# A change to a kernel

A Trainium2 kernel in raw Bass. Each change is traced through the code before it is run; then its result is given, and at the end why.

## The inputs

From the reference program:

~~~python
D_MODEL = 1024
BATCH = 1
SEQ = 512
DEPTH = 2
DIFF_HEADS = 4
DIFF_HD = 64
DIFF_W = DIFF_HEADS * 2 * DIFF_HD
MLA_HEADS = 8
MLA_NOPE = 64
MLA_ROPE = 32
MLA_V = 64
MLA_QK = MLA_NOPE + MLA_ROPE
Q_LORA = 256
KV_LORA = 128
MLA_W = MLA_HEADS * MLA_V
ROPE_THETA = 10000.0
CONV_W = 512
CONV_K = 3
N_BRANCH = 3
PEER_HEADS = 8
N_KEYS = 128
N_EXPERTS = N_KEYS * N_KEYS
PEER_DQ = 256
PEER_DK = PEER_DQ // 2
K_SUB = 16
PEER_TOPK = 16
PEER_CHUNK = 128
PLE_DIM = 256
BLOCK_Q = 128
NORM_EPS = 1e-6
NEG_INF = -1e30
IN_SPLITS = (DIFF_W, DIFF_W, DIFF_W, Q_LORA, KV_LORA, MLA_ROPE, CONV_W, CONV_W, CONV_W, N_BRANCH * D_MODEL)
D_IN = 3 * DIFF_W + Q_LORA + KV_LORA + MLA_ROPE + 3 * CONV_W + N_BRANCH * D_MODEL
kernel_name = "hybrid_diffattn_mla_shortconv_peer"
_drawn_inputs = setup_inputs
def setup_inputs(seed: int = 0) -> dict:
    key = jax.random.key(seed)
    ks = jax.random.split(key, 30)
    L, D = DEPTH, D_MODEL
    def nrm(k, shape, scale):
        return jax.random.normal(k, shape, jnp.float32) * scale
    def gain(k, shape):
        return 1.0 + 0.05 * jax.random.normal(k, shape, jnp.float32)
    return {
        "x": nrm(ks[0], (BATCH, SEQ, D), 1.0),
        "p": nrm(ks[1], (DEPTH, BATCH, SEQ, PLE_DIM), 1.0),
        "g_mix": gain(ks[2], (L, D)),
        "w_in": nrm(ks[3], (L, D, D_IN), D ** -0.5),
        "g_diff_q": gain(ks[4], (L, DIFF_HD)),
        "g_diff_k": gain(ks[5], (L, DIFF_HD)),
        "lam_q1": nrm(ks[6], (L, DIFF_HD), 0.1),
        "lam_k1": nrm(ks[7], (L, DIFF_HD), 0.1),
        "lam_q2": nrm(ks[8], (L, DIFF_HD), 0.1),
        "lam_k2": nrm(ks[9], (L, DIFF_HD), 0.1),
        "g_diff_sub": gain(ks[10], (L, 2 * DIFF_HD)),
        "g_cq": gain(ks[11], (L, Q_LORA)),
        "w_uq": nrm(ks[12], (L, Q_LORA, MLA_HEADS * MLA_QK), Q_LORA ** -0.5),
        "g_ckv": gain(ks[13], (L, KV_LORA)),
        "w_ukv": nrm(ks[14], (L, KV_LORA, MLA_HEADS * (MLA_NOPE + MLA_V)), KV_LORA ** -0.5),
        "g_mla_q": gain(ks[15], (L, MLA_QK)),
        "g_mla_k": gain(ks[16], (L, MLA_QK)),
        "conv_w": nrm(ks[17], (L, CONV_K, CONV_W), CONV_K ** -0.5),
        "w_br_diff": nrm(ks[18], (L, DIFF_W, D), DIFF_W ** -0.5),
        "w_br_mla": nrm(ks[19], (L, MLA_W, D), MLA_W ** -0.5),
        "w_br_conv": nrm(ks[20], (L, CONV_W, D), CONV_W ** -0.5),
        "w_out": nrm(ks[21], (L, D, D), D ** -0.5),
        "g_ffn": gain(ks[22], (L, D)),
        "w_query": nrm(ks[23], (L, D, PEER_HEADS * PEER_DQ), D ** -0.5),
        "sub_keys": nrm(ks[24], (L, 2, PEER_HEADS, N_KEYS, PEER_DK), PEER_DK ** -0.5),
        "u_experts": nrm(ks[25], (L, N_EXPERTS, D), D ** -0.5),
        "v_experts": nrm(ks[26], (L, N_EXPERTS, D), PEER_HEADS ** -0.5),
        "g_ple": gain(ks[27], (L, D)),
        "w_ple_gate": nrm(ks[28], (L, D, D), D ** -0.5),
        "w_ple_proj": nrm(ks[29], (L, PLE_DIM, D), PLE_DIM ** -0.5),
    }
def setup_inputs(seed=0):
    import zlib
    import numpy as np
    out = dict(_drawn_inputs(seed))
    spreads = {}
    factors = {'g_cq': 3.529,
     'g_ckv': 2.713,
     'g_mla_q': 3.8,
     'g_mla_k': 3.265,
     'g_ple': 3.558,
     'lam_q2': 3.579}
    for name, (base, spread) in spreads.items():
        noise = np.random.default_rng([zlib.crc32(name.encode()), seed]).standard_normal(out[name].shape)
        drawn = base * np.exp(spread * noise) if base else spread * noise
        out[name] = __import__('jax').numpy.asarray(drawn.astype(out[name].dtype))
    for name, factor in factors.items():
        out[name] = (out[name] * factor).astype(out[name].dtype)
    return out
~~~

## The kernel

This version passes the check below. Parts that the changes do not touch are left out, as marked.

~~~python
from contextlib import ExitStack
import numpy as np
import concourse.bass as bass
from concourse import mybir
F32 = mybir.dt.float32
U32 = mybir.dt.uint32
ALU = mybir.AluOpType
ACT = mybir.ActivationFunctionType
AX = mybir.AxisListType.X
P = 128
D = 1024
SEQ = 512
DEPTH = 2
KT = D // P
HALF = 256
STEPS = DEPTH * SEQ // HALF
# ... lines 17 to 22 stand in the diff
LATENT = QL + KVL + MROPE
HEADS, TOPK = 8, 16
HP = 2 * HEADS
ROWS = HEADS * TOPK
CANDS = 4 * TOPK + (TOPK - 4) * 4
LAMBDA_INIT = [0.8 - 0.6 * float(np.exp(-0.3 * layer)) for layer in range(DEPTH)]
SLOPES = [2.0 ** (-8.0 * (h + 1) / DH) for h in range(DH)]
# ... lines 30 to 37 stand in the diff
    NCOL += COL_N[_name]
W_SLOTS = 3
PLE_TILES = [2048, 2048, 1024] * 2
MIX_TILES = [2048, 2048, 2048] * 6
DENSE_TILES = ([2048] * 6 + [2048] * 6 + [2048] * 2 + [1536, 1024] + MIX_TILES + [2048] * 4
               + [2048] * HEADS)
NT_PLE, NT_DENSE = len(PLE_TILES), len(DENSE_TILES)
COUNTS = {
    "ple_norm": (8, 3, 0, 4), "ple_out": (2, 0, 2, 2),
# ... lines 47 to 59 stand in the diff
        return (0, part == len(TOPK_OPS) - 1, 0, TOPK_OPS[part])
    return COUNTS[stage[0]]
ROWS_IN = {
    "ple_norm": 4, "ple_out": 6, "x_norm": 4, "qkv": 4.5, "latent": 4, "conv_c": 2.2, "conv_x": 2.2, "conv_b": 2.2, "taps": 1,
    "diff_sq": 1, "diff_norm": 1, "diff_turn": 1.5, "diff_scores": 0.8, "diff_flip": 0.8, "diff_pv": 0.4, "diff_sub": 2,
    "mla_norm": 5, "mla_up": 5, "mla_sums": 4, "mla_qk": 3, "mla_rope": 4, "mla_turn": 4, "mla_scores": 1, "mla_flip": 0.8,
    "mla_pv": 0.5, "mla_out": 1.5, "gate_a": 1.7, "gate_b": 1.7, "branch_first": 1.6, "branch_more": 1.6, "mix_turn": 2,
# ... lines 67 to 79 left out
        self.evacs, self.act, self.taken, self.dve = base
# ... lines 81 to 95 left out
def choice(d, t):
    return [("topk", d, t, part) for part in range(len(TOPK_OPS))]
# ... lines 98 to 101 left out
    return out
MIX_EARLY, MIX_LATE = [], [(0, 0), (0, 1), (0, 2), (1, 0), (1, 1), (1, 2)]
MIX_SHARED = [(n, br) for n, br in MIX_EARLY + MIX_LATE if br != 1]
def attention(kind, d, heads, between):
    out, n, between = [], 2 * heads, list(between)
# ... lines 107 to 118 stand in the diff
    done = step - 1
    if step == 0:
        out += choice(0, 1)
    if done >= 0:
        out += [("ple_norm", done)] + [("ple_out", done, n) for n in range(2)]
    d = step + 1
    if d < STEPS:
        out += [("x_norm", d), ("qkv", d, 0), ("qkv", d, 1), ("diff_sq", d), ("diff_norm", d), ("qkv", d, 2), ("diff_turn", d)]
        out += attention("diff", d, DH, [("conv_c", d, 0), ("conv_c", d, 1), ("conv_x", d, 0), ("conv_x", d, 1),
                                         ("conv_b", d, 0), ("conv_b", d, 1), ("taps", d), ("latent", d)])
        out += [("diff_sub", d, t) for t in range(2)]
# ... lines 130 to 169 left out
PLAN, WHERE, TILE_DONE = timeline()
# ... lines 171 to 184 left out
        self.number = number
# ... lines 186 to 196 left out
class Rows:
    def __init__(self):
        self.next = 0
    def take(self, n):
        rows = [Row(self.next + i) for i in range(n)]
        self.next += n
        return rows
def trunk(nc, a):
    ctx = ExitStack()
    with ctx:
        def sb(name, shape, dt=F32):
            return ctx.enter_context(nc.sbuf_tensor(name, shape, dt))
        def sem(name):
            return ctx.enter_context(nc.semaphore(name))
        x = sb("x", [P, 4, D])
        kept_diff_v = sb("kept_diff_v", [P, 2, 512])
        kept_diff_kT = sb("kept_diff_kT", [P, DH, HALF])
        kept_mla_kT = sb("kept_mla_kT", [P, MH, HALF])
        kept_mla_v = sb("kept_mla_v", [P, 2, 512])
        area_kv = sb("area_kv", [P, 3072])
        h_ffn = sb("h_ffn", [P, 2, D])
        ring = sb("ring", [P, RING, 2 * D])
        wt = sb("wt", [P, W_SLOTS, 2048])
        dist = sb("dist", [P, 512])
        mask = sb("mask", [P, 512])
# ... lines 222 to 228 stand in the diff
        pT = sb("pT", [P, 2, HALF])
        experts = sb("experts", [P, 2, 2, ROWS], U32)
        gate = sb("gate", [P, 2, 2, ROWS])
        dots = sb("dots", [P, ROWS])
# ... lines 233 to 239 stand in the diff
        area_h = sb("area_h", [P, 2048])
        area_b = sb("area_b", [P, 5120])
        area_e = sb("area_e", [P, 2048])
        area_f = sb("area_f", [P, 1024])
        area_y = sb("area_y", [P, 2, 512])
        area_t = sb("area_t", [P, 3072])
        rstd_ffn = sb("rstd_ffn", [P, 2])
        hT = area_h[:, :].rearrange("p (k t) -> p k t", k=KT)
# ... lines 248 to 251 left out
        diff_qT = area_b[:, 3072:4096].rearrange("p (h t) -> p h t", h=DH)
        mla_qT = area_b[:, 3072:5120].rearrange("p (h t) -> p h t", h=MH)
# ... lines 254 to 259 left out
        diff_prob = [area_e[:, 0:1024], area_e[:, 1024:2048], area_b[:, 2048:3072]]
        diff_prob = [b.rearrange("p (m k) -> p m k", m=2) for b in diff_prob]
        mla_prob = [area_e[:, 512 * b:512 * (b + 1)] for b in range(4)]
# ... lines 263 to 273 left out
        mla_kT = [kept_mla_kT[:, :, :], area_kv[:, 0:2048].rearrange("p (h k) -> p h k", h=MH)]
# ... lines 275 to 279 left out
        cand = area_t[:, 0:2048]
        top_v = area_t[:, 2048:2560].rearrange("p (t c k) -> p t c k", t=2, c=HP)
        top_i = area_t[:, 2560:3072].bitcast(U32).rearrange("p (t c k) -> p t c k", t=2, c=HP)
        ffn_row = area_f[:, :]
        sub_keys = [area_y[:, :, :].rearrange("p c n -> p (c n)"), area_f[:, :]]
        top_f = area_h[:, 512:768].rearrange("p (h c k) -> p h c k", h=HEADS, c=2)
        best_v = area_h[:, 768:896].rearrange("p (h k) -> p h k", h=HEADS)
        best_c = area_h[:, 896:1024].bitcast(U32).rearrange("p (h k) -> p h k", h=HEADS)
        part_u = area_h[:, 1024:1280].bitcast(U32).rearrange("p (c k) -> p c k", c=2)
        part_f = area_h[:, 1280:1536].rearrange("p (c h k) -> p c h k", c=2, h=HEADS)
        part_i = area_h[:, 1536:1792].rearrange("p (c k) -> p c k", c=2)
        exps = area_h[:, 1792:1920].rearrange("p (h k) -> p h k", h=HEADS)
        lam_in = area_b[:, 4096:4096 + 4 * DHD * DEPTH].rearrange("p (l c d) -> p l c d", l=DEPTH, c=4)
# ... lines 293 to 300 stand in the diff
        ps_act = ctx.enter_context(nc.psum_tensor("ps_act", [P, 3, 512], F32))
        ps_dve = ctx.enter_context(nc.psum_tensor("ps_dve", [P, 3, 512], F32))
        ps_sum = ctx.enter_context(nc.psum_tensor("ps_sum", [P, 2, 512], F32))
        consts_loaded = sem("consts_loaded")
# ... lines 305 to 316 left out
        taken = sem("taken")
        dve_ops = sem("dve_ops")
# ... lines 319 to 329 left out
        def col(name, layer, i=0):
            j = COL_AT[name] + i
            return cols[:, layer, j:j + 1]
# ... lines 333 to 335 left out
        def _(sp):
# ... lines 337 to 340 left out
            sp.dma_start(lam_in, a["lam"]).then_inc(consts_loaded, 16)
            sp.dma_start(mla_rows[:, :, :, :], a["mla_rows"]).then_inc(consts_loaded, 16)
# ... lines 343 to 354 left out
            for step in range(-1, STEPS + 1):
                done, d = step - 1, step + 1
                if done >= 0:
                    if done >= 1:
                        sp.wait_ge(for_dve, WHERE[("ple_out", done - 1, 1)].taken + 2)
# ... lines 360 to 370 left out
                if d < STEPS:
                    sp.wait_ge(evacs, WHERE[("mla_out", d, 1)].evacs + 1)
# ... lines 373 to 375 left out
                    sp.wait_ge(evacs, WHERE[("scores", d, HEADS - 1)].evacs + 2)
                    sp.dma_start(ffn_row, a["ffn_rows"][d // 2]).then_inc(row_loaded, 16)
                if done >= 2:
                    sp.wait_ge(dve_ops, WHERE[("ple_out", done, 1)].dve + 2)
# ... lines 380 to 383 left out
        def _(pool):
            pool.iota(dist[:, :], [[1, 512]], base=-384, channel_multiplier=-1,
                      allow_small_or_imprecise_dtypes=True).then_inc(consts_made, 1)
            pool.memset(mask[:, :], 0.0).then_inc(consts_made, 1)
# ... lines 388 to 408 left out
        def _(act):
            n_bank = 0
            n_evac = 0
            n_op = 0
            def evac(out, in_, func=ACT.Copy, scale=1.0, last=True):
                nonlocal n_bank, n_evac, n_op
                act.wait_ge(for_act, n_bank + 1)
                ins = act.activation(out, in_, func, scale=scale)
                if last:
                    n_bank += 1
                    n_evac += 1
                    ins.then_inc(evacs, 1)
                else:
                    n_op += 1
                    ins.then_inc(act_ops, 1)
            def bank(width=512):
                return ps_act[:, n_bank % 3, 0:width]
            def op(*args, **kw):
                nonlocal n_op
                act.activation(*args, **kw).then_inc(act_ops, 1)
                n_op += 1
            def square_sums(at, d):
# ... lines 431 to 435 left out
                act.wait_ge(dve_ops, at.dve + 1)
                op(root[:, 0:2], mean_sq[:, 0:2], ACT.Sqrt)
            def norm(at, d, gain):
                act.wait_ge(dve_ops, at.dve)
                act.wait_ge(taken, at.taken)
# ... lines 441 to 448 left out
            def ple_out(at, d, n):
                for t in range(2):
                    act.wait_ge(taken, at.taken)
# ... lines 452 to 463 left out
            def conv_c(at, d, i):
                act.wait_ge(act_ops, at.act)
                for c in range(2):
                    evac(conv_cT[:, 2 * i + c, :], bank(HALF))
            def conv_x(at, d, i):
                pass
            def conv_b(at, d, i):
                for c in range(2):
                    evac(conv_bT[:, 2 * i + c, :], bank(HALF))
            def taps(at, d):
                pass
            def diff_norm(at, d):
                act.wait_ge(dve_ops, at.dve + 1)
# ... lines 477 to 498 stand in the diff
                evac(ydT[:, :, t * P:(t + 1) * P], bank().rearrange("p (k t) -> p k t", k=4),
                     scale=dsub_gain[:, d // 2:d // 2 + 1])
            def mla_norm(at, d):
                act.wait_ge(evacs, at.evacs)
                for t in range(2):
                    for i, (lo, hi) in enumerate(((0, QL), (QL, QL + KVL))):
                        op(area_e[:, (2 * t + i) * 256:(2 * t + i) * 256 + hi - lo], latent[:, t, lo:hi], ACT.Square,
                           accum_out=ss[:, 2 * i + t:2 * i + t + 1])
                act.wait_ge(dve_ops, at.dve + 2)
# ... lines 508 to 511 left out
            def mla_up(at, d):
                for t in range(2):
                    row = qm[:, t, :, :].rearrange("p h d -> p (h d)")
                    evac(row[:, 0:512], bank())
                    evac(row[:, 512:768], bank(256))
                    for i in range(2):
                        part = bank().rearrange("p (h d) -> p h d", h=4)
                        evac(km[:, t, 4 * i:4 * i + 4, 0:MNOPE], part[:, :, 0:MNOPE], last=False)
                        evac(mla_v[d % 2][:, t, 256 * i:256 * (i + 1)].rearrange("p (h d) -> p h d", h=4),
                             part[:, :, MNOPE:MNOPE + MV])
            def mla_qk(at, d):
                act.wait_ge(dve_ops, at.dve)
# ... lines 524 to 536 stand in the diff
            def mla_pv(at, d, i):
                t, h = divmod(i, MH)
                act.wait_ge(dve_ops, WHERE[("mla_flip", d, i)].dve + 1)
                evac(area_y[:, t, h * MV:(h + 1) * MV], bank(MV), scale=inv[:, i % 4, 0:1])
            def mla_out(at, d, t):
                evac(ymT[:, :, t * P:(t + 1) * P], bank().rearrange("p (k t) -> p k t", k=4))
            def sigmoids(at, d, n, br, t):
                if (n, br) in MIX_SHARED[1:]:
                    n0, br0 = MIX_SHARED[MIX_SHARED.index((n, br)) - 1]
                    free = WHERE[("branch_more" if br0 else "branch_first", d, n0, br0)]
                    act.wait_ge(taken, free.taken + 2)
                    act.wait_ge(dve_ops, free.dve + (2 if br0 else 0))
# ... lines 549 to 563 left out
            def scores(at, d, i):
                act.wait_ge(act_ops, at.act)
                if i >= 4:
                    act.wait_ge(dve_ops, WHERE[("rank", d, i - 4)].dve + 20)
                else:
                    act.wait_ge(dve_ops, WHERE[("query", d, 0)].dve)
# ... lines 570 to 574 left out
            def topk(at, d, t, part):
                if part == len(TOPK_OPS) - 1:
                    act.wait_ge(dve_ops, at.dve + 1)
                    op(exps, exps, ACT.Exp)
            stage = dict(ple_norm=ple_norm, ple_out=ple_out, x_norm=x_norm, qkv=qkv, latent=latents, conv_c=conv_c,
                         conv_x=conv_x, conv_b=conv_b, taps=taps, diff_sq=nothing, diff_norm=diff_norm, diff_turn=diff_turn,
                         diff_scores=diff_scores, diff_flip=diff_flip, diff_pv=diff_pv, diff_sub=diff_sub, mla_norm=mla_norm,
                         mla_up=mla_up, mla_sums=nothing, mla_qk=mla_qk, mla_rope=nothing, mla_turn=mla_turn, mla_scores=mla_scores,
                         mla_flip=mla_flip, mla_pv=mla_pv, mla_out=mla_out, gate_a=gate_a, gate_b=gate_b, branch_first=nothing,
# ... lines 584 to 586 left out
            def serve(n):
                for row in rows.take(n):
                    j = slice(row.j, row.j + 1)
                    act.wait_ge(dots_ready, row.number + 1)
                    act.activation(dots[:, j], dots[:, j], ACT.Gelu).then_inc(gelu_ready, 1)
                    act.wait_ge(gelu_ready, row.number + 1)
                    act.activation(weight[:, j], dots[:, j], ACT.Copy, scale=gate[:, row.step % 2, row.tile, j])\
                        .then_inc(weight_ready, 1)
                    if row.by_pe:
                        act.wait_ge(weight_ready, row.number + 1)
# ... lines 597 to 602 left out
            act.activation(lam[:, :, 0:2], lam[:, :, 0:2], ACT.Exp).then_inc(consts_made, 1)
# ... lines 604 to 610 left out
        def _(dve):
            n_bank = 0
            n_op = 0
            def op(ins):
                nonlocal n_op
                ins.then_inc(dve_ops, 1)
                n_op += 1
            def take(ins):
                nonlocal n_bank
                ins.then_inc(taken, 1)
                n_bank += 1
            def bank(width=512):
                dve.wait_ge(for_dve, n_bank + 1)
                return ps_dve[:, n_bank % 3, 0:width]
            def link():
                dve.wait_ge(dve_ops, n_op)
            def mean(out, in_, n):
                op(dve.tensor_scalar(out, in_, 1.0 / n, EPS, ALU.mult, ALU.add))
            def norm(at, d, ffn):
                g0 = 2 * (d % 2)
                dve.wait_ge(taken, n_bank)
# ... lines 632 to 644 left out
            def ple_out(at, d, n):
# ... lines 646 to 650 left out
                dve.wait_ge(taken, n_bank)
# ... lines 652 to 658 left out
            def conv_x(at, d, i):
                dve.wait_ge(evacs, WHERE[("conv_c", d, 1)].evacs + 2)
# ... lines 661 to 663 left out
            def taps(at, d):
# ... lines 665 to 669 left out
                dve.wait_ge(taken, n_bank)
# ... lines 671 to 674 left out
                            op(dve.tensor_scalar(ycT[:, c, :], u, col("conv", d // 2, c), None, ALU.mult))
                        else:
                            op(dve.scalar_tensor_tensor(ycT[:, c, :], u, col("conv", d // 2, 4 * j + c), ycT[:, c, :],
                                                        ALU.mult, ALU.add))
                    link()
                dve.wait_ge(evacs, WHERE[("conv_b", d, 1)].evacs + 2)
# ... lines 681 to 689 left out
            def diff_norm(at, d):
# ... lines 691 to 694 left out
                op(dve.reciprocal(rstd[:, :], root))
                link()
                groups = flat.rearrange("p (g d) -> p g d", d=DHD)
                op(dve.tensor_tensor(groups, groups, rstd[:, :].unsqueeze(2).to_broadcast([P, 32, DHD]), ALU.mult))
            def window(m, d, t):
                g = 2 * (d % 2) + t
                return m[:, 384 - g * P:512]
            def diff_scores(at, d, i):
                t, h = divmod(i, DH)
                b, w = i % 3, (2 * (d % 2) + t + 1) * P
# ... lines 705 to 723 stand in the diff
                y = area_y[:, t, :]
                dve.wait_ge(evacs, at.evacs)
                link()
                op(dve.tensor_tensor(scratch[:, :], y, y, ALU.mult))
                link()
                op(dve.tensor_reduce(ss[:, 0:4], scratch[:, :].rearrange("p (g d) -> p g d", d=P), AX, ALU.add))
# ... lines 730 to 732 left out
                op(dve.reciprocal(rstd[:, 0:4], root[:, 0:4]))
# ... lines 734 to 736 left out
            def mla_norm(at, d):
# ... lines 738 to 747 left out
            kr = latent[:, :, QL + KVL:LATENT]
            q16 = area_b[:, 0:1536].rearrange("p (g d) -> p g d", d=MQK)
            k16 = area_b[:, 1536:3072].rearrange("p (g d) -> p g d", d=MQK)[:, :, 0:MNOPE]
            def mla_sums(at, d):
# ... lines 752 to 766 left out
                op(dve.tensor_reduce(ss_rope, kr2, AX, ALU.add))
                link()
                kss = ss[:, 16:32].rearrange("p (t h) -> p t h", t=2)
                op(dve.tensor_tensor(kss, kss, ss_rope.unsqueeze(2).to_broadcast([P, 2, MH]), ALU.add))
                link()
                mean(mean_sq, ss, MQK)
            def mla_qk(at, d):
                gq, gk = mla_rows[:, d // 2, 0, :], mla_rows[:, d // 2, 1, :]
                dve.wait_ge(act_ops, at.act + 1)
                op(dve.reciprocal(rstd[:, :], root))
                link()
# ... lines 778 to 786 stand in the diff
                krs = scratch[:, 64:128].rearrange("p (t d) -> p t d", t=2)
                cos, sin = rope_cos[:, g0:g0 + 2, :], rope_sin[:, g0:g0 + 2, :]
                hr = MROPE // 2
                op(dve.tensor_tensor(krs[:, :, 0:hr], kr[:, :, hr:MROPE], sin[:, :, 0:hr], ALU.mult))
                op(dve.tensor_tensor(krs[:, :, hr:MROPE], kr[:, :, 0:hr], sin[:, :, hr:MROPE], ALU.mult))
                link()
                op(dve.tensor_tensor(kr, kr, cos, ALU.mult))
                link()
                op(dve.tensor_tensor(kr, kr, krs, ALU.add))
# ... lines 796 to 807 left out
                for t in range(2):
                    xr = qm[:, t, :, MNOPE:MQK]
                    c = rope_cos[:, g0 + t, :].unsqueeze(1).to_broadcast([P, MH, MROPE])
                    op(dve.tensor_tensor(xr, xr, c, ALU.mult))
                link()
                for t in range(2):
                    xr = qm[:, t, :, MNOPE:MQK]
                    op(dve.tensor_tensor(xr, xr, turned[:, t, :, :], ALU.add))
            def mla_scores(at, d, i):
# ... lines 817 to 826 stand in the diff
                op(dve.reciprocal(inv[:, b, 0:1], total[:, b, 0:1]))
            def branch(at, d, n, br):
                g = mix_gates[1 + n if br == 1 else 0]
                for t in range(2):
                    dve.wait_ge(evacs, WHERE[("gate_b" if t else "gate_a", d, n, br)].evacs + 1)
                    to = mixed[:, t, n * 512:(n + 1) * 512] if br == 0 else g[:, t, :]
                    take(dve.tensor_tensor(to, bank(), g[:, t, :], ALU.mult))
                if br:
                    dve.wait_ge(taken, n_bank)
# ... lines 836 to 844 left out
            def rank(at, d, i):
# ... lines 846 to 848 left out
                for lo in (0, 8):
                    for values, v, n in lists:
                        op(dve.max(v[:, lo:lo + 8], values))
                    link()
                    for values, v, n in lists:
                        op(dve.max_index(n[:, lo:lo + 8], v[:, lo:lo + 8], values))
                    if lo == 0:
                        link()
                        for values, v, n in lists:
                            op(dve.match_replace(values, v[:, 0:8], values, LOWEST))
                        link()
# ... lines 860 to 866 stand in the diff
                    for lo, hi, js in ((0, 4, 16), (4, 16, 4)):
                        at0 = lo * 16
                        box = [P, HEADS, hi - lo, js]
                        op(dve.tensor_tensor(
# ... lines 871 to 877 stand in the diff
                    link()
                    for h in range(HEADS):
                        op(dve.max_index(best_c[:, h, 0:8], best_v[:, h, 0:8], lists[:, h, :]))
                elif part == 2:
                    for h in range(HEADS):
                        op(dve.match_replace(lists[:, h, :], best_v[:, h, 0:8], lists[:, h, :], LOWEST))
                    link()
                    for h in range(HEADS):
                        op(dve.max(best_v[:, h, 8:16], lists[:, h, :]))
                elif part == 3:
                    for h in range(HEADS):
                        op(dve.max_index(best_c[:, h, 8:16], best_v[:, h, 8:16], lists[:, h, :]))
                    link()
                    number = best_c.rearrange("p h k -> p (h k)")
                    place = part_f.rearrange("p c h k -> p c (h k)")
# ... lines 893 to 916 stand in the diff
                    op(dve.tensor_tensor(exps, best_v, best_v[:, :, 0:1].to_broadcast([P, HEADS, TOPK]),
                                         ALU.subtract))
                    dve.wait_ge(act_ops, at.act + 1)
                    op(dve.tensor_reduce(esum, exps, AX, ALU.add))
                    link()
                    op(dve.reciprocal(esum, esum))
                    link()
                    op(dve.tensor_tensor(gate[:, d % 2, t, :].rearrange("p (h k) -> p h k", h=HEADS), exps,
                                         esum.unsqueeze(2).to_broadcast([P, HEADS, TOPK]), ALU.mult))
            stage = dict(ple_norm=ple_norm, ple_out=ple_out, x_norm=x_norm, qkv=nothing, latent=nothing,
                         conv_c=nothing, conv_x=conv_x, conv_b=nothing, taps=taps, diff_sq=diff_sq, diff_norm=diff_norm,
                         diff_turn=nothing, diff_scores=diff_scores, diff_flip=diff_flip, diff_pv=nothing, diff_sub=diff_sub,
                         mla_norm=mla_norm, mla_up=nothing, mla_sums=mla_sums, mla_qk=mla_qk, mla_rope=mla_rope,
                         mla_turn=nothing,
                         mla_scores=mla_scores, mla_flip=mla_flip, mla_pv=nothing, mla_out=nothing, gate_a=nothing, gate_b=nothing,
# ... lines 932 to 936 left out
            def make_h(step):
                link()
                dve.wait_ge(taken, n_bank)
# ... lines 940 to 944 left out
            def dot(row):
# ... lines 946 to 949 left out
                dve.scalar_tensor_tensor(u, u, 1.0, h_ffn[:, row.tile, :], ALU.mult, ALU.mult,
                                         accum_out=dots[:, row.j:row.j + 1]).then_inc(dots_ready, 1)
            def add_row():
                row = waiting.pop(0)
                xs = x[:, 2 * (row.step % 2) + row.tile, :]
                dve.wait_ge(weight_ready, row.number + 1)
# ... lines 956 to 959 left out
            def add_sum():
                row = ended.pop(0)
                while waiting and waiting[0].number <= row.number:
                    add_row()
                xs = x[:, 2 * (row.step % 2) + row.tile, :]
                dve.wait_ge(pe_rows, PE_BEFORE[row.number + 1])
                dve.wait_ge(dve_rows, row.number + 1 - PE_BEFORE[row.number + 1])
                dve.tensor_tensor(xs, ps_sum[:, :, :].rearrange("p b n -> p (b n)"), xs, ALU.add).then_inc(sum_added, 1)
            def serve(n, last=False):
                if n and ended:
                    add_sum()
                for row in rows.take(n):
# ... lines 972 to 974 left out
                    if not row.by_pe:
                        waiting.append(row)
# ... lines 977 to 987 left out
            products = scratch[:, 0:4 * DHD].rearrange("p (l c d) -> p l c d", l=DEPTH, c=2)
            n_setup = 0
            def make(ins):
                nonlocal n_setup
                ins.then_inc(setup_done, 1)
                n_setup += 1
                dve.wait_ge(setup_done, n_setup)
            pairs = lam_in.rearrange("p l (c two) d -> p l c two d", two=2)
            for layer in range(DEPTH):
# ... lines 997 to 1003 stand in the diff
            dve.wait_ge(consts_made, 7)
            for layer in range(DEPTH):
                make(dve.tensor_tensor(lam[:, layer, 2:3], lam[:, layer, 1:2], lam[:, layer, 0:1], ALU.subtract))
                make(dve.tensor_scalar(lam[:, layer, 3:4], lam[:, layer, 2:3], LAMBDA_INIT[layer], None, ALU.subtract))
            for step, row, rest in PLAN:
# ... lines 1009 to 1011 left out
                for (name, d, *more), at, units in row:
                    assert (n_bank, n_op) == (at.taken, at.dve), (name, d, more, n_bank, n_op, at.taken, at.dve)
# ... lines 1014 to 1018 left out
        def _(pe):
# ... lines 1020 to 1026 left out
            def dve_bank(k=0):
                if n_dve + k >= 3:
                    pe.wait_ge(taken, n_dve + k - 2)
# ... lines 1030 to 1092 left out
            def norm(at, d, source):
                pe.wait_ge(dve_ops, at.dve + 4)
# ... lines 1095 to 1143 left out
            def conv(at, d, i):
# ... lines 1145 to 1149 left out
            def diff_turn(at, d):
                pe.wait_ge(dve_ops, at.dve)
# ... lines 1152 to 1160 left out
            def diff_scores(at, d, i):
                t, h = divmod(i, DH)
                w = (2 * (d % 2) + t + 1) * P
                pe.wait_ge(evacs, WHERE[("diff_turn", d)].evacs + 8)
                for m in range(2):
                    b = dve_bank()
                    lo, hi = m * DHD, (m + 1) * DHD
# ... lines 1168 to 1173 left out
            def times_v(i, blocks, v, h, dv, flipped):
                bank = act_bank()
                pe.wait_ge(evacs, flipped + 1)
                for k in range(blocks):
                    ins = pe.matmul(bank[:, 0:dv], probT[:, i % 2, k, :], v[k // 2][:, k % 2, h * dv:(h + 1) * dv],
# ... lines 1179 to 1185 stand in the diff
                times_v(i, 2 * (d % 2) + t + 1, diff_v, h, P, WHERE[("diff_flip", d, i)].evacs)
            def turn_rows(t):
                bank = act_bank()
                for k in range(4):
                    ins = pe.transpose(bank[:, k * P:(k + 1) * P], area_y[:, t, k * P:(k + 1) * P], ident[:, :])
                to_act(ins)
            def diff_sub(at, d, t):
                pe.wait_ge(dve_ops, at.dve + 5)
                turn_rows(t)
            def mla_norm(at, d):
                pe.wait_ge(dve_ops, at.dve + 5)
                for k in range(3):
                    turn_tiles(lambda t: latent[:, t, k * P:(k + 1) * P])
            def mla_up(at, d):
# ... lines 1200 to 1212 left out
            def mla_turn(at, d):
                pe.wait_ge(dve_ops, at.dve)
# ... lines 1215 to 1217 left out
            def mla_scores(at, d, i):
                t, h = divmod(i, MH)
                w = (2 * (d % 2) + t + 1) * P
                pe.wait_ge(evacs, WHERE[("mla_turn", d)].evacs + 16)
                b = dve_bank()
                to_dve(scores_of(b, mla_qT[0:MQK, h, t * P:(t + 1) * P], [kT[0:MQK, h, :] for kT in mla_kT], w))
            def mla_flip(at, d, i):
                pe.wait_ge(act_ops, WHERE[("mla_scores", d, i)].act + 1)
                flip(mla_prob[i % 4], 2 * (d % 2) + i // MH + 1)
            def mla_pv(at, d, i):
                t, h = divmod(i, MH)
                times_v(i, 2 * (d % 2) + t + 1, mla_v, h, MV, WHERE[("mla_flip", d, i)].evacs)
            def mla_out(at, d, t):
# ... lines 1231 to 1250 left out
            def branch(at, d, n, br):
                w = tile().rearrange("p (k n) -> p k n", k=4)
                if br == 1:
                    pe.wait_ge(evacs, WHERE[("mla_out", d, 1)].evacs + 1)
                if br == 0:
                    pe.wait_ge(evacs, WHERE[("diff_sub", d, 1)].evacs + 1)
                if br == 2:
                    pe.wait_ge(dve_ops, WHERE[("taps", d)].dve + 15)
# ... lines 1259 to 1266 left out
            def mix_turn(at, d):
                pe.wait_ge(dve_ops, at.dve)
# ... lines 1269 to 1279 left out
            def scores(at, d, i):
                pe.wait_ge(evacs, WHERE[("query", d, i)].evacs + 2)
# ... lines 1282 to 1289 left out
            stage = dict(ple_norm=ple_norm, ple_out=ple_out, x_norm=x_norm, qkv=qkv, latent=latents, conv_c=conv,
                         conv_x=conv_x, conv_b=conv, taps=nothing, diff_sq=nothing, diff_norm=nothing, diff_turn=diff_turn,
                         diff_scores=diff_scores, diff_flip=diff_flip, diff_pv=diff_pv, diff_sub=diff_sub, mla_norm=mla_norm,
                         mla_up=mla_up, mla_sums=nothing, mla_qk=nothing, mla_rope=nothing, mla_turn=mla_turn, mla_scores=mla_scores,
                         mla_flip=mla_flip, mla_pv=mla_pv, mla_out=mla_out, gate_a=gate_a, gate_b=gate_b, branch_first=branch,
# ... lines 1295 to 1308 left out
def _layer_weights(w, layer):
    out = np.zeros((NT_PLE + NT_DENSE, P, 2048), np.float32)
    at = 0
# ... lines 1312 to 1336 left out
    for n, br in MIX_EARLY + MIX_LATE:
        by_rows(w_in[:, first + D * br:first + D * (br + 1)], n)
        put(_tiles(w[names[br]][layer], 4, 512)[0, n])
    for n in range(2):
        by_rows(w["w_out"][layer], n)
    cut = _tiles(w["w_query"][layer], KT, 256)
    for i in range(HP // 2):
        put(cut[0, i])
    assert at == len(out)
    return out
# ... lines 1347 to 1356 stand in the diff
def kernel(**inputs):
    from concourse import bacc
    from concourse.bass_utils import run_bass_kernel_spmd
    w = {k: np.asarray(v) for k, v in inputs.items()}
    half = MROPE // 2
    angle = np.arange(SEQ, dtype=np.float32)[:, None] * (
        10000.0 ** (-np.arange(half, dtype=np.float32) / half)).astype(np.float32)[None, :]
    cos = np.concatenate([np.cos(angle), np.cos(angle)], axis=1)
    sin = np.concatenate([-np.sin(angle), np.sin(angle)], axis=1)
    arrays = {
        "x": w["x"].reshape(4, P, D),
        "pT": w["p"].reshape(DEPTH, SEQ, 2, P).transpose(0, 3, 2, 1),
        "weights": np.stack([_layer_weights(w, layer) for layer in range(DEPTH)]),
        "keys": w["sub_keys"].reshape(DEPTH, 2, 2, HEADS // 2, P, P).transpose(0, 2, 5, 3, 1, 4)
# ... lines 1371 to 1377 stand in the diff
        **{f"uv{layer}": np.concatenate([w["u_experts"][layer], w["v_experts"][layer]], axis=1) for layer in range(DEPTH)},
    }
    arrays = {"in_" + k: np.ascontiguousarray(v) for k, v in arrays.items()}
    nc = bacc.Bacc("TRN2", target_bir_lowering=False, num_devices=1, dynamic_dma_scratch_size=4096)
    aps = {k[3:]: nc.dram_tensor(k, v.shape, F32, kind="ExternalInput").ap() for k, v in arrays.items()}
# ... lines 1383 to 1386 left out
~~~

## The check

Each version is built for the chip and then run in the instruction-level simulator with its race detector on. The run must end, and the outputs must be finite and agree with the reference within bounds. A version can fail by a data race, a semaphore race, a deadlock, NaN or inf, wrong values, a read of memory that it has not written, or a refusal by the build. The simulator fills memory that was never written with NaN and refuses most reads of bytes that still belong to an earlier tile.

## Change 1, to the kernel above

~~~diff
--- before.py
+++ after.py
@@ -17,6 +17,7 @@
 EPS = 1e-6
 MASKED = -1e30
 LOWEST = -3e38
+HIGHEST = 3e38
 DH, DHD = 4, 64
 MH, MQK, MNOPE, MROPE, MV = 8, 96, 64, 32, 64
 QL, KVL = 256, 128
@@ -30,8 +31,8 @@
 RING = 8
 STEP_ROWS = 2 * ROWS
 DIAGS = 4
-COLS = ["g_mix", "g_ple", "g_ffn", "g_dq", "g_dk", "g_dsub", "g_cq", "g_ckv", "conv"]
-COL_N = dict(g_mix=KT, g_ple=KT, g_ffn=KT, g_dq=1, g_dk=1, g_dsub=1, g_cq=2, g_ckv=1, conv=12)
+COLS = ["g_mix", "g_ple", "g_ffn", "g_dq", "g_dk", "g_dsub", "g_cq", "g_ckv", "g_mq", "g_mk", "conv"]
+COL_N = dict(g_mix=KT, g_ple=KT, g_ffn=KT, g_dq=1, g_dk=1, g_dsub=1, g_cq=2, g_ckv=1, g_mq=1, g_mk=1, conv=12)
 COL_AT, NCOL = {}, 0
 for _name in COLS:
     COL_AT[_name] = NCOL
@@ -47,13 +48,13 @@
     "x_norm": (8, 3, 0, 4), "qkv": (2, 0, 0, 0), "latent": (2, 0, 0, 0),
     "conv_c": (2, 0, 0, 0), "conv_x": (0, 0, 2, 0), "conv_b": (2, 0, 0, 0), "taps": (0, 0, 0, 15),
     "diff_sq": (0, 0, 0, 2), "diff_norm": (0, 1, 0, 3), "diff_turn": (8, 0, 0, 0),
-    "diff_scores": (0, 2, 2, 2), "diff_flip": (1, 0, 0, 4), "diff_pv": (1, 0, 0, 0), "diff_sub": (1, 1, 0, 5),
-    "mla_norm": (3, 5, 0, 5), "mla_up": (8, 4, 0, 0), "mla_sums": (0, 0, 0, 8), "mla_qk": (0, 1, 0, 6), "mla_rope": (0, 0, 0, 14), "mla_turn": (16, 0, 0, 0),
-    "mla_scores": (0, 1, 1, 1), "mla_flip": (1, 0, 0, 1), "mla_pv": (1, 0, 0, 0), "mla_out": (1, 0, 0, 0),
+    "diff_scores": (0, 2, 2, 0), "diff_flip": (1, 0, 0, 3), "diff_pv": (1, 0, 0, 0), "diff_sub": (1, 1, 0, 5),
+    "mla_norm": (3, 5, 0, 5), "mla_up": (8, 4, 0, 0), "mla_sums": (0, 0, 0, 8), "mla_qk": (0, 1, 0, 5), "mla_rope": (0, 0, 0, 14), "mla_turn": (16, 0, 0, 0),
+    "mla_scores": (0, 1, 1, 0), "mla_flip": (1, 0, 0, 1), "mla_pv": (1, 0, 0, 0), "mla_out": (1, 0, 0, 0),
     "gate_a": (1, 0, 0, 0), "gate_b": (1, 0, 0, 0), "branch_first": (0, 0, 2, 0), "branch_more": (0, 0, 2, 2), "mix_turn": (8, 0, 0, 0), "out": (0, 0, 2, 0),
     "ffn_norm": (8, 3, 0, 4), "query": (2, 0, 0, 0), "scores": (2, 0, 0, 0), "rank": (0, 0, 0, 20),
 }
-TOPK_OPS = [3, 16, 16, 16, 3, 3, 4]
+TOPK_OPS = [3, 16, 16, 16, 4, 4, 4]
 def counts(stage):
     if stage[0] == "topk":
         part = stage[3]
@@ -107,12 +108,12 @@
     for i in range(n + 3):
         if i < n:
             out.append((kind + "_scores", d, i))
-        if i >= 1 and between:
-            out.append(between.pop(0))
         if 2 <= i < n + 2:
             out.append((kind + "_flip", d, i - 2))
         if i >= 3:
             out.append((kind + "_pv", d, i - 3))
+        if i >= 1 and between:
+            out.append(between.pop(0))
     return out + between
 def stages_of(step):
     out = []
@@ -222,7 +223,7 @@
         ident = sb("ident", [P, P])
         diag = sb("diag", [P, DIAGS, P])
         cols = sb("cols", [P, DEPTH, NCOL])
-        mla_rows = sb("mla_rows", [P, DEPTH, 2, MQK])
+        mla_rows = sb("mla_rows", [P, DEPTH, 2, MROPE])
         rope_cos = sb("rope_cos", [P, 4, MROPE])
         rope_sin = sb("rope_sin", [P, 4, MROPE])
         iota = sb("iota", [P, TOPK])
@@ -233,7 +234,8 @@
         weight = sb("weight", [P, ROWS])
         tail = sb("tail", [P, 4, 2])
         lam = sb("lam", [P, DEPTH, 4])
-        dq_gain = sb("dq_gain", [P, DEPTH])
+        dq_gain = sb("dq_gain", [P, DEPTH, DH])
+        mq_gain = sb("mq_gain", [P, DEPTH])
         dsub_gain = sb("dsub_gain", [P, DEPTH])
         stats = sb("stats", [P, 128])
         scratch = sb("scratch", [P, 512])
@@ -293,8 +295,8 @@
         ss = stats[:, 0:32]
         mean_sq = stats[:, 32:64]
         root = stats[:, 64:96]
-        soft = sb("soft", [P, 5, 4, 2])
-        top, neg_top, total, inv, inv_lam = (soft[:, i, :, :] for i in range(5))
+        soft = sb("soft", [P, 4, 4, 2])
+        neg_top, total, inv, inv_lam = (soft[:, i, :, :] for i in range(4))
         rstd = sb("rstd", [P, 32])
         esum = stats[:, 114:122]
         ss_rope = stats[:, 122:124]
@@ -477,22 +479,23 @@
                 op(root[:, 0:32], mean_sq[:, 0:32], ACT.Sqrt)
             def diff_turn(at, d):
                 for h in range(DH):
-                    evac(diff_qT[:, h, :], bank(HALF), scale=dq_gain[:, d // 2:d // 2 + 1])
+                    evac(diff_qT[:, h, :], bank(HALF), scale=dq_gain[:, d // 2, h:h + 1])
                     evac(diff_kT[d % 2][:, h, :], bank(HALF), scale=col("g_dk", d // 2))
             def width_of(d, t):
                 return (2 * (d % 2) + t + 1) * P
             def diff_scores(at, d, i):
                 b, w = i % 3, width_of(d, i // DH)
-                act.wait_ge(dve_ops, at.dve + 2)
+                act.wait_ge(taken, at.taken + 2)
                 for m in range(2):
                     p = diff_prob[b][:, m, 0:w]
-                    op(p, p, ACT.Exp, bias=neg_top[:, b, m:m + 1], accum_out=total[:, b, m:m + 1])
+                    op(p, p, ACT.Exp, bias=neg_top[:, b, m:m + 1], scale=-1.0, accum_out=total[:, b, m:m + 1])
             def diff_flip(at, d, i):
                 w = width_of(d, i // DH)
                 evac(probT[:, i % 2, 0:w // P, :].rearrange("p k q -> p (k q)"), bank(w))
             def diff_pv(at, d, i):
                 t, h = divmod(i, DH)
-                evac(area_y[:, t, h * P:(h + 1) * P], bank(P))
+                act.wait_ge(dve_ops, WHERE[("diff_flip", d, i)].dve + 1)
+                evac(area_y[:, t, h * P:(h + 1) * P], bank(P), scale=inv[:, i % 4, 0:1])
             def diff_sub(at, d, t):
                 act.wait_ge(dve_ops, at.dve + 3)
                 op(root[:, 0:4], mean_sq[:, 0:4], ACT.Sqrt)
@@ -524,13 +527,13 @@
                 op(root[:, 0:32], mean_sq[:, 0:32], ACT.Sqrt)
             def mla_turn(at, d):
                 for h in range(MH):
-                    evac(mla_qT[0:MQK, h, :], bank(HALF)[0:MQK], scale=float(MQK) ** -0.5)
-                    evac(mla_kT[d % 2][0:MQK, h, :], bank(HALF)[0:MQK])
+                    evac(mla_qT[0:MQK, h, :], bank(HALF)[0:MQK], scale=mq_gain[0:MQK, d // 2:d // 2 + 1])
+                    evac(mla_kT[d % 2][0:MQK, h, :], bank(HALF)[0:MQK], scale=col("g_mk", d // 2)[0:MQK])
             def mla_scores(at, d, i):
                 b, w = i % 4, width_of(d, i // MH)
-                act.wait_ge(dve_ops, at.dve + 1)
+                act.wait_ge(taken, at.taken + 1)
                 p = mla_prob[b][:, 0:w]
-                op(p, p, ACT.Exp, bias=neg_top[:, b, 0:1], accum_out=total[:, b, 0:1])
+                op(p, p, ACT.Exp, bias=neg_top[:, b, 0:1], scale=-1.0, accum_out=total[:, b, 0:1])
             def mla_flip(at, d, i):
                 w = width_of(d, i // MH)
                 evac(probT[:, i % 2, 0:w // P, :].rearrange("p k q -> p (k q)"), bank(w))
@@ -705,19 +708,16 @@
                 dve.wait_ge(evacs, WHERE[("diff_flip", d, i - 3)].evacs + 1 if i >= 3 else at.evacs)
                 link()
                 for m in range(2):
-                    take(dve.scalar_tensor_tensor(diff_prob[b][:, m, 0:w], window(dist, d, t), SLOPES[h], bank(w),
-                                                  ALU.mult, ALU.add))
-                dve.wait_ge(taken, n_bank)
-                for m in range(2):
-                    op(dve.tensor_reduce(neg_top[:, b, m:m + 1], diff_prob[b][:, m, 0:w], AX, ALU.max, negate=True))
+                    take(dve.tensor_tensor_reduce(diff_prob[b][:, m, 0:w], bank(w), window(dist, d, t), -SLOPES[h], HIGHEST,
+                                                  ALU.add, ALU.min, neg_top[:, b, m:m + 1]))
             def diff_flip(at, d, i):
                 b, w = i % 3, (2 * (d % 2) + i // DH + 1) * P
                 dve.wait_ge(act_ops, WHERE[("diff_scores", d, i)].act + 2)
-                op(dve.reciprocal(inv[:, b, :], total[:, b, :]))
+                op(dve.reciprocal(inv[:, i % 4, :], total[:, b, :]))
                 link()
                 p0, p1 = diff_prob[b][:, 0, 0:w], diff_prob[b][:, 1, 0:w]
-                op(dve.tensor_scalar(inv_lam[:, b, 0:1], inv[:, b, 1:2], lam[:, d // 2, 3:4], None, ALU.mult))
-                op(dve.tensor_scalar(p0, p0, inv[:, b, 0:1], None, ALU.mult))
+                op(dve.scalar_tensor_tensor(inv_lam[:, b, 0:1], inv[:, i % 4, 1:2], lam[:, d // 2, 3:4], total[:, b, 0:1],
+                                            ALU.mult, ALU.mult))
                 link()
                 op(dve.scalar_tensor_tensor(p0, p1, inv_lam[:, b, 0:1], p0, ALU.mult, ALU.add))
             def diff_sub(at, d, t):
@@ -778,9 +778,9 @@
                 op(dve.tensor_tensor(q16, q16, rstd[:, 0:16].unsqueeze(2).to_broadcast([P, 16, MQK]), ALU.mult))
                 op(dve.tensor_tensor(k16, k16, rstd[:, 16:32].unsqueeze(2).to_broadcast([P, 16, MNOPE]), ALU.mult))
                 link()
-                op(dve.tensor_tensor(q16, q16, gq.unsqueeze(1).to_broadcast([P, 16, MQK]), ALU.mult))
-                op(dve.tensor_tensor(k16, k16, gk[:, 0:MNOPE].unsqueeze(1).to_broadcast([P, 16, MNOPE]), ALU.mult))
-                op(dve.tensor_tensor(kr, kr, gk[:, MNOPE:MQK].unsqueeze(1).to_broadcast([P, 2, MROPE]), ALU.mult))
+                turning = q16[:, :, MNOPE:MQK]
+                op(dve.tensor_tensor(turning, turning, gq.unsqueeze(1).to_broadcast([P, 16, MROPE]), ALU.mult))
+                op(dve.tensor_tensor(kr, kr, gk.unsqueeze(1).to_broadcast([P, 2, MROPE]), ALU.mult))
             def mla_rope(at, d):
                 g0 = 2 * (d % 2)
                 link()
@@ -817,10 +817,8 @@
                 t = i // MH
                 b, w = i % 4, (2 * (d % 2) + t + 1) * P
                 dve.wait_ge(evacs, WHERE[("mla_flip", d, i - 4)].evacs + 1 if i >= 4 else at.evacs)
-                take(dve.tensor_tensor_reduce(mla_prob[b][:, 0:w], bank(w), window(mask, d, t), 1.0, LOWEST,
-                                              ALU.add, ALU.max, top[:, b, 0:1]))
-                dve.wait_ge(taken, n_bank)
-                op(dve.tensor_scalar(neg_top[:, b, 0:1], top[:, b, 0:1], -1.0, None, ALU.mult))
+                take(dve.tensor_tensor_reduce(mla_prob[b][:, 0:w], bank(w), window(mask, d, t), -1.0, HIGHEST,
+                                              ALU.add, ALU.min, neg_top[:, b, 0:1]))
             def mla_flip(at, d, i):
                 b = i % 4
                 dve.wait_ge(act_ops, WHERE[("mla_scores", d, i)].act + 1)
@@ -860,7 +858,6 @@
             def topk(at, d, t, part):
                 sums = cand.rearrange("p (h i j) -> p h i j", h=HEADS, i=TOPK)
                 lists = cand.rearrange("p (h c) -> p h c", h=HEADS)[:, :, 0:CANDS]
-                shape = [P, HEADS, TOPK, TOPK]
                 link()
                 if part == 0:
                     pair = top_v[:, t, :, :].rearrange("p (h c) k -> p h c k", c=2)
@@ -871,7 +868,9 @@
                             lists[:, :, at0:at0 + (hi - lo) * js].rearrange("p h (i j) -> p h i j", j=js),
                             pair[:, :, 0, lo:hi].unsqueeze(3).to_broadcast(box),
                             pair[:, :, 1, 0:js].unsqueeze(2).to_broadcast(box), ALU.add))
-                    op(dve.tensor_copy(top_f.rearrange("p h c k -> p (h c k)"), top_i[:, t, :, :].rearrange("p c k -> p (c k)")))
+                    op(dve.scalar_tensor_tensor(top_f.rearrange("p h c k -> p (h c) k"),
+                                                iota[:, :].unsqueeze(1).to_broadcast([P, HP, TOPK]), 128.0, top_i[:, t, :, :],
+                                                ALU.mult, ALU.add))
                 elif part == 1:
                     for h in range(HEADS):
                         op(dve.max(best_v[:, h, 0:8], lists[:, h, :]))
@@ -893,24 +892,26 @@
                     by_16, by_4 = part_i[:, 0, :], part_i[:, 1, :]
                     op(dve.tensor_scalar(part_u[:, 0, :], number, 4, None, ALU.logical_shift_right))
                     op(dve.tensor_scalar(part_u[:, 1, :], number, 2, None, ALU.logical_shift_right))
-                    op(dve.tensor_copy(by_16, number))
+                    op(dve.tensor_scalar(by_16, number, 128.0, None, ALU.mult))
                     link()
-                    op(dve.tensor_copy(place, part_u[:, :, :]))
+                    op(dve.tensor_scalar(place, part_u[:, :, :], 128.0, None, ALU.mult))
                     link()
-                    op(dve.scalar_tensor_tensor(place[:, 0, :], place[:, 1, :], -12.0, place[:, 0, :], ALU.add, ALU.max))
+                    op(dve.scalar_tensor_tensor(place[:, 0, :], place[:, 1, :], -12.0 * 128, place[:, 0, :], ALU.add, ALU.max))
                     link()
                     op(dve.scalar_tensor_tensor(by_4, place[:, 0, :], -4.0, by_16, ALU.mult, ALU.add))
                     op(dve.scalar_tensor_tensor(by_16, place[:, 0, :], -16.0, by_16, ALU.mult, ALU.add))
                     link()
-                    op(dve.scalar_tensor_tensor(place[:, 1, :], by_4, -48.0, by_16, ALU.add, ALU.max))
+                    op(dve.scalar_tensor_tensor(place[:, 1, :], by_4, -48.0 * 128, by_16, ALU.add, ALU.max))
                 elif part < 6:
                     c = part - 4
-                    op(dve.tensor_tensor(sums, part_f[:, c, :, :].unsqueeze(3).to_broadcast(shape),
-                                         iota[:, :].unsqueeze(1).unsqueeze(1).to_broadcast(shape), ALU.is_equal))
+                    boxes = [(slice(lo, lo + 8), n, [P, HEADS, 8, n]) for lo, n in ((0, 8), (8, TOPK))]
+                    for ks, n, shape in boxes:
+                        op(dve.tensor_tensor(sums[:, :, ks, 0:n], top_f[:, :, c, 0:n].unsqueeze(2).to_broadcast(shape),
+                                             part_f[:, c, :, ks].unsqueeze(3).to_broadcast(shape), ALU.subtract))
                     link()
-                    op(dve.tensor_tensor(sums, sums, top_f[:, :, c, :].unsqueeze(2).to_broadcast(shape), ALU.mult))
-                    link()
-                    op(dve.tensor_reduce(part_i[:, c, :], cand.rearrange("p (g i) -> p g i", i=TOPK), AX, ALU.add))
+                    found = part_i[:, c, :].rearrange("p (h k) -> p h k", h=HEADS)
+                    for ks, n, shape in boxes:
+                        op(dve.tensor_reduce(found[:, :, ks].bitcast(U32), sums[:, :, ks, 0:n].bitcast(U32), AX, ALU.min))
                 else:
                     dve.scalar_tensor_tensor(experts[:, d % 2, t, :], part_i[:, 0, :], 128.0, part_i[:, 1, :],
                                              ALU.mult, ALU.add).then_inc(experts_ready, 1)
@@ -997,7 +998,9 @@
                 make(dve.tensor_tensor(products[:, layer, :, :], pairs[:, layer, :, 0, :], pairs[:, layer, :, 1, :], ALU.mult))
             for layer in range(DEPTH):
                 make(dve.tensor_reduce(lam[:, layer, 0:2], products[:, layer, :, :], AX, ALU.add))
-                make(dve.tensor_scalar(dq_gain[:, layer:layer + 1], col("g_dq", layer), float(DHD) ** -0.5, None, ALU.mult))
+                for h in range(DH):
+                    make(dve.tensor_scalar(dq_gain[:, layer, h:h + 1], col("g_dq", layer), float(DHD) ** -0.5 / SLOPES[h], None, ALU.mult))
+                make(dve.tensor_scalar(mq_gain[:, layer:layer + 1], col("g_mq", layer), float(MQK) ** -0.5, None, ALU.mult))
                 make(dve.tensor_scalar(dsub_gain[:, layer:layer + 1], col("g_dsub", layer), 1.0 - LAMBDA_INIT[layer],
                                        None, ALU.mult))
             dve.memset(scratch[:, 0:1], 0.0).then_inc(consts_made, 1)
@@ -1179,7 +1182,7 @@
                                     start=(k == 0), stop=(k == blocks - 1))
                 to_act(ins)
             def diff_flip(at, d, i):
-                pe.wait_ge(dve_ops, at.dve + 4)
+                pe.wait_ge(dve_ops, at.dve + 3)
                 flip(diff_prob[i % 3][:, 0, :], 2 * (d % 2) + i // DH + 1)
             def diff_pv(at, d, i):
                 t, h = divmod(i, DH)
@@ -1347,10 +1350,13 @@
 def _layer_columns(w, layer):
     def split(v):
         return v.reshape(-1, P).T
+    def plain(v):
+        return np.concatenate([v[:MNOPE], np.ones(P - MNOPE, np.float32)])[:, None]
     return np.concatenate([
         split(w["g_mix"][layer]), split(w["g_ple"][layer]), split(w["g_ffn"][layer]),
         np.tile(w["g_diff_q"][layer], 2)[:, None], np.tile(w["g_diff_k"][layer], 2)[:, None],
         w["g_diff_sub"][layer][:, None], split(w["g_cq"][layer]), split(w["g_ckv"][layer]),
+        plain(w["g_mla_q"][layer]), plain(w["g_mla_k"][layer]),
         w["conv_w"][layer].reshape(-1, P).T], axis=1)
 def _everywhere(v):
     return np.ascontiguousarray(np.broadcast_to(v, (P, *v.shape)))
@@ -1371,7 +1377,7 @@
         .reshape(DEPTH, 2, P, HEADS * P),
         "cols": np.stack([_layer_columns(w, layer) for layer in range(DEPTH)], axis=1),
         "ffn_rows": np.stack([_everywhere(w["g_ffn"][layer]) for layer in range(DEPTH)]),
-        "mla_rows": _everywhere(np.stack([w["g_mla_q"], w["g_mla_k"]], axis=1)),
+        "mla_rows": _everywhere(np.stack([w["g_mla_q"][:, MNOPE:], w["g_mla_k"][:, MNOPE:]], axis=1)),
         "lam": _everywhere(np.stack([w["lam_q1"], w["lam_k1"], w["lam_q2"], w["lam_k2"]], axis=1)),
         "rope": np.stack([cos, sin]).reshape(2, 4, P, MROPE).transpose(0, 2, 1, 3).astype(np.float32),
         "ident": np.eye(P, dtype=np.float32),
~~~

### Trace

**Step 1. Hunks in order.**
- `HIGHEST` is new, and columns `g_mq`, `g_mk` are added.
- COUNTS: diff_scores DVE ops 2→0, diff_flip 4→3, mla_qk 6→5, mla_scores 1→0. `TOPK_OPS` parts 4 and 5 go 3→4.
- `attention`: the `between` stage moves behind flip and pv.
- Tiles: `mla_rows` is narrower, `dq_gain` is per head, `mq_gain` is new, `soft` loses `top`.
- ACT: per-head q scale, waits on `taken`, Exp with `scale=-1.0`, diff_pv scaled by `inv[:, i % 4]`, mla_turn gains.
- DVE: fused scores with a min, lambda folded with `total`, mla gains only on the rope part, and a new top-k lookup.
- Setup makes more gains; the PE flip waits for +3; host columns and rows change.

**Step 2. Counts.** diff_scores has two `take`s and no op: (2,0). diff_flip has reciprocal, `inv_lam`, final: 3, and PE waits `at.dve + 3`, the final op. mla_scores has one take. mla_qk: reciprocal, q16, k16, turning, kr: 5. topk part 0: two box adds plus one: 3. Part 3: 8+2+1+1+1+2+1 = 16. Parts 4 and 5: two subtracts, two reduces: 4. The DVE assertion on `(n_bank, n_op)` holds for all of these.

**Step 3. Diff score arithmetic.** The query is scaled by 64^-0.5/SLOPES[h]; the slopes are 2^-2, 2^-4, 2^-6, 2^-8, so the division is exact. The new output is (s/slope + dist)·(-slope) = -(s + slope·dist), and its minimum is minus the maximum. Exp of -1·p + neg_top gives exp(s' - max). A masked entry of about -1e30 becomes at least +4e27, below 3e38, and its Exp is 0. This takes the scale as applied before the reduction. The Trainium skill does not say; the former mla call had scale 1.0, so nothing printed tests that reading. It stays a small risk.

**Step 4. Can ACT read `neg_top` too early?** ACT waits `taken >= at.taken + 2`, and each take carries the accumulator. The old mla code read `top` after only `dve.wait_ge(taken, n_bank)`, so `taken` covers that output.

**Step 5. Reuse of diff slots.** DVE scores(3) writes diff_prob[0] and neg_top[0] after waiting for the evac of flip(0). That evac follows PE flip(0), which waited for the last DVE op of flip(0), itself behind both Exps. ACT scores(3) writes `total[0]` only after the takes of scores(3), so the new read of `total[:, b, 0:1]` in flip(0) is done. The same chain covers i=7 against flip(4).

**Step 6. mla `total`.** ACT scores(4) formerly waited on `dve_ops`, which covered the reciprocal of flip(0) reading `total[0]`. Now it waits only for the take of scores(4). PE mla_flip(0) waits on ACT alone, so the evac does not cover the reciprocal. Is it ordered? The reciprocal stands in iteration 2, the take in iteration 4, both on VectorE. The PSUM page of the Trainium skill calls that queue strict FIFO. Issue order alone is not completion, but the vector page says an op does not start until the pipe empties unless not held. The take also starts behind DVE waits: its evac wait reaches `mla_flip(0)`. More work lies between: scores(3) and flip(1), whose Exp wait comes from ACT. This is the thinnest edge. The old code leans on the mirror case: `inv[:, 2]` is rewritten by mla_flip(14), while pv(10) reads it under `evacs`; the last DVE wait on `evacs` is flip(11), counted before pv(10), so only the `act_ops` of a later ACT op orders it. A later increment on a compute op of one engine thus covers its earlier compute ops under this race detector.

**Step 7. `inv` for diff.** flip(i) writes `inv[:, i % 4]`; pv(i) waits `diff_flip.dve + 1`, exactly the reciprocal. flip(4) rewrites slot 0 after the Exps of scores(4), which ACT issues in iteration 4, behind pv(0) in iteration 3: the edge of step 6 again. Values: inv0·(p0 + p1·inv1·lam·total0) equals the old sum.

**Step 8. Stage order.** The order within iteration 5 becomes scores(5), flip(3), pv(2), between. ACT, DVE and PE walk one PLAN with `at` recomputed, so banks rotate alike. DVE scores(i) needs the evac of flip(i-3), issued in iteration i-1, so no cycle arises. The conv buffers' layouts are left out; those stages already interleaved with live attention slots.

**Step 9. mla gains.** Column `plain` is 64 gains then 64 ones; concatenation order matches COLS. The q evac multiplies nope rows by g·96^-0.5 and rope rows by 96^-0.5; `turning` multiplies rope by `gq` before mla_rope. k: `kr` gets `gk`, nope rows get `g_mk`. `gq` is [P,32] and DMA shape (2,2,32) fits. The rope precedes no missing gain. `link()` separates q16 from `turning`.

**Step 10. Setup.** `mq_gain` and all `dq_gain` entries go through `make` before the DVE increment of `consts_made`. ACT's first wait is in omitted lines; the old `dq_gain` travelled the same route. SBUF shrinks slightly: mla_rows loses 1024 bytes per partition.

**Step 11. Top-k keys.** `top_f` = 128·a + idx. part_f holds 128·place: for number 64, 16·128 - 12·128 = 512 = 4·128; j = 64-16-48 = 0. For number 63: i = 3, by_16 gives 15·128, by_4 gives 3·128, max 15·128. Difference: a=place gives idx in 0..127; a greater gives ≥128; a smaller gives ≤ -1, whose bits exceed every positive pattern. The uint32 minimum is the pattern of idx.

**Step 12. Is that minimum exact?** VectorE converts integers to fp32, exact only below 2^24 in general, and 5.0 has bits 0x40A00000. But magnitudes are integers up to 2047, 11 significant bits, so the low 13 bits of each pattern are zero. At most 19 significant bits remain, exact in fp32 and back. idx 0 gives +0, pattern 0. No rounding breaks it.

**Step 13. Boxes.** For result k<8, (i+1)(j+1) ≤ k+1 bounds both places by 7, so n=8 suffices; k 8..15 uses 16. Only written parts of `sums` are reduced. Operands have three free dimensions. Reductions follow `link()`, and the next part's leading `link()` guards the rewrite of `sums`. Min is not an additive low-precision accumulation. `top_i` U32 beside an F32 input is converted on read.

**Step 14. Weighing.** No certain fault appears. The riskiest access is ACT's write of `total` behind `taken` alone, closed by in-order VectorE work and the mirror dependence in step 6. Remaining doubts are the scale before the reduction and builder acceptance of the bitcast reduce. The forecast is a pass.

Verdict before the run: it passes the check (chance of passing: 83 in 100).

### Result

The version passed the check. It also gave the right result on a Trainium2 chip.

## Why change 1 passed

A near version deadlocked:

~~~text
DeadlockException: Deadlock detected!
simulate(): machine quiescent with 6 timeline(s) still parked — deadlock:
  Core 0: DVE waits for ACT, ACT waits for PE, PE waits for DVE.
  Core 0: DVE is stuck at I-12548 (EventSemaphore, just before kernel.py:711): evacs (Sem114) is 24 and must be >= 25. ACT I-4693 (Activation, kernel.py:418) would add 1, but ACT is stuck at it; 707 more instructions would add to it.
  Core 0: ACT is stuck at I-4693 (Activation, kernel.py:418): bank_for_act (Sem112) is 24 and must be >= 25. PE I-19287 (Matmult, kernel.py:1175) would add 1, but comes 1 instruction after I-19286, where PE is stuck; 707 more instructions would add to it.
[cut]
~~~

From that version to this one:

~~~diff
--- before.py
+++ after.py
@@ -1183,5 +1183,5 @@
                 to_act(ins)
             def diff_flip(at, d, i):
-                pe.wait_ge(dve_ops, at.dve + 4)
+                pe.wait_ge(dve_ops, at.dve + 3)
                 flip(diff_prob[i % 3][:, 0, :], 2 * (d % 2) + i // DH + 1)
             def diff_pv(at, d, i):
~~~

The easiest place to break was PE's `diff_flip` wait. The change removes both DVE ops from `diff_scores` and one from `diff_flip`. Flip 0 therefore makes exactly three `dve_ops` increments: the reciprocal, `inv_lam`, and the final product that writes `p0`. `pe.wait_ge(dve_ops, at.dve + 3)` waits for exactly that last one.

The near version kept `at.dve + 4`. After flip 0, neither `conv_c` nor DVE `diff_scores` 3 adds to `dve_ops`. Scores 3 first waits for `WHERE[("diff_flip", d, i - 3)].evacs + 1`, so flip 1, which would supply the fourth increment, stands behind that wait.

The counts for the first half give 8 (`x_norm`) + 6 (`qkv`) + 8 (`diff_turn`) + 2 (`conv_c`) = 24 evacs, and flip 0's is number 25. The message shows this: DVE wants `evacs` 25, ACT wants `bank_for_act` 25, and PE is stuck one instruction before the Matmult that would add it. The message does not name the semaphore of PE's blocked instruction, but it says that PE waits for DVE, and the only line that differs is this `dve_ops` wait. The deciding rule is from the code and the message: a wait must not need an increment that stands behind its own result.

The trace in hindsight. The forecast was right. Step 2 decided it: three ops in `diff_flip`, matched by PE's `+ 3`; step 8 adds that flip(i-3) is issued in iteration i-1.

Step 3: "at least +4e27" is false; 1e30/256 is about 3.9e27, which is harmless.

Step 6: "This is the thinnest edge" is false, and so is step 14's "behind `taken` alone". ACT `mla_pv` 0 runs before ACT `mla_scores` 4 and waits `WHERE[("mla_flip", d, i)].dve + 1`, which is the reciprocal that reads `total[:, b, 0:1]`.

Step 7: "the edge of step 6 again" is false for slot 0. DVE `diff_scores` 5 stands before DVE `diff_flip` 4 and waits for flip 2's evac, and that count already includes the evac of `diff_pv` 0.

The pass settles, for these inputs, the scale before the reduction and the build's acceptance of the bitcast reduce. Steps 8 and 10 rested partly on left-out lines.

To carry over. When a change removes increments from a stage, recount every numeric wait on that semaphore. Check also whether the next increment stands behind a wait for the waiting engine's own output.
